# A change to a kernel

A Trainium2 kernel in raw Bass. Each change is traced through the code before it is run; then its result is given, and at the end why.

## The inputs

From the reference program:

~~~python
D_MODEL = 2048
BATCH = 1
SEQ = 256
DEPTH = 1
DILATED_GROUPS = ((128, 1), (512, 4), (2048, 16))
N_ATTN_GROUPS = len(DILATED_GROUPS)
HEADS_PER_GROUP = 4
HEAD_DIM = 128
N_ATTN_HEADS = N_ATTN_GROUPS * HEADS_PER_GROUP
QKV_W = N_ATTN_HEADS * HEAD_DIM
ATTN_OUT = HEADS_PER_GROUP * HEAD_DIM
REL_BUCKETS = 32
REL_MAX_DIST = 2048
D_INNER = 2 * D_MODEL
SSM_HEAD_DIM = 64
SSM_HEADS = D_INNER // SSM_HEAD_DIM
SSM_GROUPS = 8
HEADS_PER_SSM_GROUP = SSM_HEADS // SSM_GROUPS
D_STATE = 128
CONV_K = 4
CHUNK = 128
CONV_DIM = D_INNER + 2 * SSM_GROUPS * D_STATE
D_FF = ((8 * D_MODEL // 3 + 255) // 256) * 256
SPLITS = (QKV_W, QKV_W, QKV_W, D_INNER, CONV_DIM, SSM_HEADS, D_MODEL, D_MODEL)
N_IN = sum(SPLITS)
EPS = 1e-6
BRANCH_WIDTH = D_MODEL // 2
N_BRANCH = 3
PLE_DIM = 256
NORM_EPS = 1e-6
LRU_BLOCK = 64
LRU_BLOCKS = BRANCH_WIDTH // LRU_BLOCK
CONV_WIDTH = 4
LRU_C = 8.0
NSA_HEADS = BRANCH_WIDTH // HEAD_DIM
NSA_KV_HEADS = 2
CMP_BLOCK = 32
CMP_STRIDE = 16
def setup_inputs(seed=0):
    out = dict(first_inputs(seed))
    for name, value in second_inputs(seed + 1).items():
        if name != "x":
            out[name + "_2"] = value
    return out
def setup_inputs(seed=0):
    import zlib
    import numpy as np
    out = dict(_drawn_inputs(seed))
    spreads = {}
    factors = {'b_mod': 3.621,
     'conv_b': 8.0,
     'd_skip': 4.404,
     'ssm_norm_w': 3.161,
     'conv_b_2': 2.744,
     'lru_ba_2': 52.161,
     'lru_bx_2': 22.084,
     'cmp_pos_2': 8.0,
     'nsa_q_gain_2': 8.0,
     'nsa_k_gain_2': 8.0,
     'fox_q_gain_2': 8.0,
     'fox_k_gain_2': 8.0}
    for name, (base, spread) in spreads.items():
        noise = np.random.default_rng([zlib.crc32(name.encode()), seed]).standard_normal(out[name].shape)
        drawn = base * np.exp(spread * noise) if base else spread * noise
        out[name] = jnp.asarray(drawn.astype(out[name].dtype))
    for name, factor in factors.items():
        out[name] = (out[name] * factor).astype(out[name].dtype)
    return out
~~~

## The kernel

This version passes the check below. Parts that the changes do not touch are left out, as marked.

~~~python
from contextlib import ExitStack
import numpy as np
import concourse.bass as bass
from concourse import mybir
F32 = mybir.dt.float32
F32R = mybir.dt.float32r
ALU = mybir.AluOpType
ACT = mybir.ActivationFunctionType
AX = mybir.AxisListType
P = 128
S = 256
D = 2048
DT = D // P
# ... lines 14 to 19 left out
PHASES = [
    ("ple", 2, 8), ("qs", 12, 12), ("qkv", 24, 24), ("dt", 1, 1), ("gs", 16, 16),
    ("ssm0", 40, 40), ("sp0", 16, 16), ("ssm1", 40, 40), ("sp1", 16, 16),
    ("ap", 4, 8), ("ga", 16, 16), ("wo", 16, 16),
    ("fi", 88, 88), ("fo", 64, 16),
    ("lx", 8, 8), ("lg", 8, 8), ("bf", 1, 1), ("nq", 20, 20), ("cmp", 8, 2), ("bra", 24, 32),
    ("ng", 8, 8), ("fx", 24, 24), ("brb", 24, 32), ("fg", 8, 8), ("brc", 24, 32),
    ("w2", 16, 16), ("pg", 16, 16),
]
C0, E0 = {}, {}
_c = _e = 0
for _n, _k, _r in PHASES:
    C0[_n], E0[_n] = _c, _e
    _c, _e = _c + _k, _e + _r
CHUNKS = _c
KFO = 11
NFO = 64
CST = [
    ("c", 16), ("bmod", 96), ("n1", 16), ("n2", 16), ("fin", 16), ("cw", 48 * 4), ("cb", 48),
    ("dtb", 1), ("alog", 1), ("dsk", 32), ("ssmn", 32), ("rel", 12),
    ("b2", 125), ("cw2", 32), ("cb2", 8), ("ba", 8), ("bx", 8), ("lam", 8), ("pos", 64),
# ... lines 41 to 55 left out
def first_and_second_block(nc, w16, w11, wm, cst_d, onehot, xt, pt, wab, cw2, out):
    ctx = ExitStack()
    with ctx:
# ... lines 59 to 61 left out
        def sb(name, shape, offset, dt=F32):
            return nc.alloc_sbuf_tensor_at(name, shape, dt, offset=offset)
# ... lines 64 to 87 left out
        def C(name, a=0, n=1):
            return cst[:, CO[name] + a:CO[name] + a + n]
        def Cd(name, a):
            return cst[:, CO[name] + a:CO[name] + a + 1]
        ident = C("ident", 0, 128)
# ... lines 93 to 108 left out
        qkv = sb("qkv", [P, 36, S], W)
# ... lines 110 to 156 left out
        x2T = sb("x2T", [P, DT, S], W + 49152)
# ... lines 158 to 163 left out
        tm2 = sb("tm2", [P, 4, S], W + 98304)
# ... lines 165 to 178 left out
        nk = sb("nk", [P, 20, S], R2)
# ... lines 180 to 193 left out
        fx = sb("fx", [P, 24, S], R2)
# ... lines 195 to 205 left out
        x1f_d = nc.dram_tensor("x1f_d", [P, DT * S], F32, kind="Internal").ap()
# ... lines 207 to 216 left out
        shaped = sem("shaped")
# ... lines 218 to 234 left out
        acts_ok = sem("acts_ok")
# ... lines 236 to 254 left out
        x1_st, x2_in = sem("x1_st"), sem("x2_in")
# ... lines 256 to 264 left out
        yb_ok = sem("yb_ok")
        zf_ok, gn_mm, gn_ok = sem("zf_ok"), sem("gn_mm"), sem("gn_ok")
        kp_ok, cw2_in, kc_mm, kc_ev = sem("kp_ok"), sem("cw2_in"), sem("kc_mm"), sem("kc_ev")
        hq, hm, hv, hr = sem("head_squares"), sem("head_sum"), sem("head_recip"), sem("head_root")
        hn_ok = sem("head_normed")
        ln_ok = sem("logs_taken")
        hct_mm, hct_ev = sem("hidden_turned"), sem("hidden_moved")
        tm_free = sem("tm_free")
# ... lines 273 to 279 stand in the diff
        YB = (3, 4, 0, 1)
        XT = (1, 5, 3, 4)
        B2, _b = {}, 0
        for name, n in (("lx", 8), ("lg", 8), ("mga", 16), ("bf", 1), ("nq", 20), ("ng", 8), ("mgb", 16),
                        ("fx", 24), ("fg", 8), ("mgc", 16)):
            B2[name] = _b
            _b += n
        NSA_N = [0, 2, 4, 6, 12, 16]
        BATCH = [(kind, 4 * g, q) for g in range(2) for q in (1, 0) for kind in range(3)]
        BATCH += [(3, 4 * g, q) for g in range(2) for q in (1, 0)]
        NSA_B = 12
        RIDES = {b: [2 * b + 2, 2 * b + 3] for b in range(10)} | {10: [22], 11: [23]}
        RIDES |= {NSA_B + b: [4 * b + n for n in range(4)] for b in range(4)}
# ... lines 293 to 306 stand in the diff
                    REGION.append((2 + i, 0))
                elif triple:
                    REGION.append(((e + 1) % 2 if t == 0 else E0[name] % 2, 1 if t == 2 else 0))
# ... lines 310 to 316 stand in the diff
        def acc_of(e):
            bank, half = REGION[e]
            if bank >= 2:
                return pw[:, bank - 2, :]
            return accp[:, bank, :] if WIDE[e] else accp[:, bank, half * S:half * S + S]
        def out_of(n):
            by_dve, count = FREED[n - 1]
            return (summed if by_dve else evac), count
# ... lines 325 to 328 left out
        for n0, c0, k, per in ((8, C0["qkv"] + 2, 16, 1.4), (12, C0["sp0"] + 4, 12, 1), (15, C0["sp1"] + 4, 12, 1), (18, C0["ga"] + 2, 4, 3),
                               (19, C0["wo"] + 2, 4, 2), (20, C0["fi"] + 10, 16, 4)):
            for i in range(k):
                MPIECE.setdefault(c0 + int(i * per), []).append(int(4 * n0) + i)
        MWAIT = {C0["sp0"] + 3: (grp, 5), C0["sp1"] + 3: (grp, 9), C0["fi"] + 3: (used, 2 * C0["fi"])}
# ... lines 334 to 338 left out
        for m in range(32):
            on_dve = m >= 8 and m % 4 < 2
            _d += on_dve
            MBY.append((on_dve, _d, m + 1 - _d))
# ... lines 343 to 356 left out
        def _(sp):
            sp.dma_start(cst[:, :], cst_d).then_inc(cst_in, 16)
            def piece(m):
# ... lines 360 to 363 left out
                if 6 <= m < 32:
                    on_dve, by_dve, by_pe = MBY[m - 6]
                    sp.wait_ge(mod_used_d if on_dve else mod_used, by_dve if on_dve else by_pe)
                b = MORDER[m // 4]
                sp.dma_start(mod_slot(m), wm[one(b), m % 4].rearrange("a p k n -> p (a k) n")).then_inc(mod_landed(m)[0], 16)
            def load(c):
# ... lines 370 to 376 left out
                elif C0["fo"] <= c < C0["lx"]:
                    n = c - C0["fo"]
                    sp.dma_start(raw[:, c % 4, 0:KFO, :], w11[n:n + 1].rearrange("a p k n -> p (a k) n")).then_inc(raw_in[c % 4], 16)
                else:
                    n = c if c < C0["fo"] else c - NFO
# ... lines 382 to 393 left out
            for c in range(C0["qkv"], CHUNKS):
# ... lines 395 to 399 left out
            for n in range(4):
# ... lines 401 to 403 left out
                sp.dma_start(out[:, n * 4 * S:(n + 1) * 4 * S],
                             x2T[:, 4 * n:4 * n + 4, :].rearrange("p k n -> p (k n)")).then_inc(out_st, 16)
# ... lines 406 to 408 left out
        def _(pe):
            def chunk(c, e, rhs, nk=16, start=True, stop=True, after=None):
                if start:
                    pe.wait_ge(*out_of(after or e - 1))
                pe.wait_ge(lo_done, c + 1)
                for k in range(nk):
                    x2 = rhs(k)
                    wh, wl = whi[:, c % 4, k, :], wlo[:, c % 4, k, :]
                    first, last = start and k == 0, stop and k == nk - 1
                    mm = product(acc_of(e), wh, wl, x2, first, last, WIDE[e])
                    if k == 7 or k == nk - 1:
# ... lines 420 to 449 left out
            def leads(c, e, ready, hi, lo, n, rms, quarters_of=None):
                for i in range(4):
                    acc = acc_of(e + i)
                    pe.wait_ge(lo_done, c + i + 1)
                    for k in range(16):
# ... lines 455 to 464 left out
                        elif quarters_of == i and k in (3, 11):
                            mm.then_inc(lead_q, 1)
            def triple(c, e, n, after):
                pe.wait_ge(*out_of(after))
# ... lines 469 to 500 left out
            def halves(c, e, rhs, kts, ms=1, hs=range(2), last=1):
                pe.wait_ge(lo_done, c + 1)
                for h in hs:
                    n = 8 // kts // ms
                    for r in range(n):
                        eh = e + (h * n + r)
                        if eh >= 2:
                            pe.wait_ge(*out_of(eh - 1))
# ... lines 509 to 530 left out
            for q in range(4):
# ... lines 532 to 541 left out
                if q == 0:
                    pe.wait_ge(*out_of(8))
# ... lines 544 to 551 left out
            for c in range(C0["qkv"], C0["gs"]):
                e = E0["qkv"] + c - C0["qkv"]
                chunk(c, e, acts, after={E0["qkv"]: E0["qs"] + 6, E0["qkv"] + 1: E0["qs"] + 8}.get(e))
                if c in MSUM:
                    mod_block(MSUM[c])
            pe.wait_ge(*out_of(E0["qs"] + 12))
            pe.wait_ge(oneh_in, 16)
            pe.wait_ge(mod_ok, 12)
            for g in range(3):
                mm = pe.matmul(pw[0:4, g, :], C("rel", 4 * g, 4)[0:33, :], oneh[0:33, g, :], start=True, stop=True)
# ... lines 562 to 565 left out
            for n in range(6):
                if n >= 2:
                    pe.wait_ge(tp_ev, n - 1)
                for m in range(2):
                    for t in range(2):
                        mm = pe.transpose(pw[:, 4 + n % 2, (2 * m + t) * P:(2 * m + t + 1) * P],
                                          qkv[:, 24 + 2 * n + m, t * P:(t + 1) * P], ident)
                mm.then_inc(tp_mm, 1)
            def logits(u):
                j, q = UNITS[u]
                nk = P * (q + 1)
# ... lines 577 to 581 left out
                for g in range(3):
                    mm = pe.matmul(flat[:, g * S:g * S + nk], qkv[:, 4 * g + j, q * P:(q + 1) * P],
# ... lines 584 to 677 left out
            def opened(h):
                c0, e0 = C0[f"sp{h}"], E0[f"sp{h}"]
                for i in range(3):
                    if i < 2:
                        pe.wait_ge(*out_of(e0 + i - 1))
# ... lines 683 to 713 left out
            for c in range(4):
                pe.wait_ge(lo_done, C0["ap"] + c + 1)
                for h in range(2):
                    e = E0["ap"] + 2 * c + h
                    pe.wait_ge(*out_of(e - 1))
# ... lines 719 to 727 left out
            eight("wo", merged, late(merged, 15, acts_ok, 2))
            leads(C0["fi"], E0["fi"], 0, lambda k: uh2[k // 8][:, k % 8, :], lambda k: ul2[k // 8][:, k % 8, :], SW,
                  lambda: rms_summed(2, S))
            triple(C0["fi"] + 4, E0["fi"] + 4, 1, E0["fi"])
            for c in range(C0["fi"] + 7, C0["fo"]):
                chunk(c, E0["fi"] + c - C0["fi"], acts, after=E0["fi"] + 5 if c == C0["fi"] + 7 else None)
                if c in MSUM:
                    mod_block(MSUM[c])
            def down(i):
                for m in range(2):
                    for q in range(4):
                        rhs = lambda k, q=q: hid2[:, KFO * q + k]
                        if i == 0 and m == 0 and q == 3:
                            rhs = late(rhs, KFO - 1, acts_ok, 4)
                        chunk(C0["fo"] + 4 * m + q + 8 * i, E0["fo"] + m + 2 * i, rhs,
                              nk=KFO, start=q == 0, stop=q == 3)
# ... lines 744 to 752 left out
            def branch_chunk(ph, n):
                c, e = C0["br" + ph] + n, E0["br" + ph] + n // 3 * 4 + n % 3
# ... lines 755 to 757 left out
                def rhs(k):
                    if n == 2 and ph == "a" and k == 0:
                        pe.wait_ge(acts_ok, 7)
                    if n == 2 and ph == "b" and k == 0:
                        pe.wait_ge(yb_ok, 8)
                    if n == 2 and ph == "c":
                        pe.wait_ge(yb_ok, 8 + k + 1)
# ... lines 765 to 768 left out
            triple(C0["lx"] + 4, E0["lx"] + 4, 2, E0["lx"])
# ... lines 770 to 808 left out
            for j in range(8):
# ... lines 810 to 812 left out
                if j % 4 == 0:
                    pe.wait_ge(*out_of(e - 1))
# ... lines 815 to 822 left out
            pe.wait_ge(*out_of(E0["cmp"] + 2))
# ... lines 824 to 836 left out
            transposes([nk[:, n, :] for n in (14, 15, 18, 19)], 6)
            head_sum(6, 30)
            branch_chunk("a", 1)
            def att_logits(b):
# ... lines 841 to 847 left out
                for r in range(4):
# ... lines 849 to 851 left out
                    qq = (fx if kind == 3 else nk)[:, h, q * P:(q + 1) * P]
                    kk = (kcT[:, 15 * kv:15 * kv + 15], nk[:, 12 + kv, 0:n], nk[:, 16 + kv, 0:n], fx[:, 8 + h, 0:n])[kind]
# ... lines 854 to 868 left out
            def att_values(b):
# ... lines 870 to 875 left out
                for r in range(4):
                    o = pw[:, 4, r * P:(r + 1) * P]
                    ts = range(q + 1 if kind else 1)
                    for t in ts:
                        if kind == 0:
                            l, x = vcn[0:15, kv, :], pT2[0:15, b % 2, 2 * r, :]
                        elif kind == 3:
# ... lines 883 to 902 left out
            for c in range(8):
                chunk(C0["ng"] + c, E0["ng"] + c, acts)
            for c in range(25):
                if c < 24:
                    chunk(C0["fx"] + c, E0["fx"] + c, acts)
                if c == 1:
                    pe.wait_ge(zf_ok, 2)
                    pe.wait_ge(aF, 8 + sum(x < NSA_B for x in CLOSED))
                    for t in range(2):
                        mm = pe.transpose(pw[:, 4, t * P:(t + 1) * P], zf[:, t * P:(t + 1) * P], ident)
                    mm.then_inc(gn_mm, 1)
# ... lines 914 to 920 stand in the diff
                branch_chunk("b", n)
            for c in range(8):
                chunk(C0["fg"] + c, E0["fg"] + c, acts)
            for n in range(24):
# ... lines 925 to 927 left out
            sixteen("w2", merged2, late(merged2, 15, acts_ok, 8), {8: lambda: rms_summed(4, S, sqF[:, 0, :])})
            pe.wait_ge(h_ok, 1)
            sixteen("pg", acts, late(acts, 15, h_ok, 2))
        @block.scalar
        def _(act):
            def hi(c):
# ... lines 934 to 938 left out
                k = KFO if C0["fo"] <= c < C0["lx"] else 16
# ... lines 940 to 942 left out
            def take(c, e, out, func=ACT.Copy, n=S, rows=P, **kw):
                act.wait_ge(used, 2 * (c + SHARED[e]) + 2)
                bank, half = REGION[e]
                act.activation(out, accp[0:rows, bank, half * S:half * S + n], func, **kw).then_inc(evac, 1)
# ... lines 947 to 950 left out
            def inverse_root(o, v, t, scale=1.0, bias=None):
                kw = {} if bias is None else {"bias": bias}
# ... lines 953 to 963 left out
            act.activation(cact[:, :], C("c", 0, 16), ACT.Silu).then_inc(cact_ok, 1)
            act.wait_ge(x_in, 16)
            act.activation(sqX[:, 8:16, :], xT[:, 8:16, :], ACT.Square).then_inc(e_sq, 1)
            for n in range(2):
                act.activation(nudge[:, n:n + 1], C("c", n, 1), ACT.Copy).then_inc(silu_d, 1)
            act.activation(nudge[:, 2:3], C("c"), ACT.Copy).then_inc(s0_ev, 1)
# ... lines 970 to 989 left out
            for q in range(4):
# ... lines 991 to 995 left out
                if q == 0:
                    embed_take(1, 1)
                    act.wait_ge(*out_of(8))
# ... lines 999 to 1002 left out
            hi(C0["qkv"])
            for g in range(3):
                act.wait_ge(used, 2 * (C0["qs"] + 9 + g) + 2)
                for i in range(4 * g, 4 * g + 4):
                    act.activation(qkv[:, i, :], QACC[i], ACT.Copy).then_inc(evac, 1)
                if g == 0:
                    hi(C0["qkv"] + 1)
            for c in range(C0["qkv"], C0["dt"]):
# ... lines 1011 to 1017 left out
            act.activation(aneg[0:64, :], C("alog")[0:64, :], ACT.Exp).then_inc(spe, 1)
# ... lines 1019 to 1024 left out
            def gs_take(c):
# ... lines 1026 to 1028 left out
                take(C0["gs"] + c, E0["gs"] + c, gsb[:, c % 8, :], ACT.Sigmoid)
                if c % 4 == 3:
                    n = c // 4
                    act.wait_ge(*out_of(E0["gs"] + c + 1))
# ... lines 1033 to 1045 left out
            def bias(u):
                j, q = UNITS[u]
                nk = P * (q + 1)
                src = bass.AP(tensor=bw_d.tensor, offset=bw_d.offset + j * P * 1536 + 255 - P * q,
                              ap=[[1535, P], [512, 3], [1, nk]])
                act.dma_start(biasT[:, u % 2, :, 0:nk], src).then_inc(bias_in[u % 2], 16)
            gs_take(1)
            act.wait_ge(brow_st, 80)
            bias(0)
# ... lines 1055 to 1058 left out
            for u in range(8):
                if u + 1 < 8:
                    if u:
                        act.wait_ge(aA, u)
                    bias(u + 1)
                j, q = UNITS[u]
                act.wait_ge(aA, u + 1)
                act.activation(lgt[:, u % 2, 0:3, 0:P * (q + 1)], lgt[:, u % 2, 0:3, 0:P * (q + 1)], ACT.Exp,
                               bias=nmx[:, u % 2, 0:1], accum_out=sums[:, u % 2, 0:1]).then_inc(aX, 1)
# ... lines 1068 to 1078 left out
            def group(i, h, gg):
# ... lines 1080 to 1084 left out
                for j in range(10):
# ... lines 1086 to 1088 left out
                    if 1 <= j <= 6:
                        act.wait_ge(conv_d, 6 * g + 2 + j)
                        o = bct[:, gg, j - 1, :] if j <= 2 else xs[:, gg, j - 3, :]
                        act.activation(o, cv[:, (j - 1) % 2, :], ACT.Silu).then_inc(silu_d, 1)
                    if j == 2:
# ... lines 1094 to 1096 left out
                        for r in range(8):
                            for t in range(2):
                                act.activation(dec[:, r, t, :], acb[:, r, t, :], ACT.Relu, scale=-1.0, bias=acn[:, t, one(g * 8 + r)])
# ... lines 1100 to 1108 left out
                    if j < 6:
                        act.wait_ge(conv_d, 6 * g + 1 + j)
                        take(c, e, ub[:, j % 2, 3:259])
# ... lines 1112 to 1114 left out
                    else:
                        if j == 6:
                            act.wait_ge(grp, g + 1)
                        take(c, e, sz[:, j - 6, :], ACT.Silu)
# ... lines 1119 to 1125 left out
            def shape(e, buf, func, **kw):
                act.wait_ge(*out_of(e + 1))
                act.activation(buf, buf, func, **kw).then_inc(shaped, 1)
# ... lines 1129 to 1156 left out
            for i in range(4):
# ... lines 1158 to 1160 left out
                for j in range(4 * i, 4 * i + 4):
# ... lines 1162 to 1164 left out
                    take(C0["ga"] + j, E0["ga"] + j, tm[:, j % 4, :], ACT.Sigmoid)
# ... lines 1166 to 1168 left out
            def unnormed(j):
                act.wait_ge(*out_of(E0["wo"] + j + 1))
                act.activation(sqw[:, j % 2, :], x1[:, j, :], ACT.Square)
                act.activation(uh2[j // 8][:, j % 8, 0:S], x1[:, j, :], ACT.Copy, scale=gain2[:, one(j)]).then_inc(u_hi, 1)
            for j in range(16):
                split_hi(C0["wo"] + j + 1)
                if j:
                    unnormed(j - 1)
            hi(C0["fi"] + 2)
# ... lines 1178 to 1181 left out
            hi(C0["fi"] + 3)
            log_root(2, rstd[:, :], xq[:, 1, :], xq[:, 0, :])
            for n in range(4, 8):
                hi(C0["fi"] + n)
                hi_quarter(n, nx)
            for j in range(2 * FF_T):
                if j >= 6:
                    split_hi(C0["fi"] + j + 1)
                if j % 2 == 0:
                    if j < 4:
                        shape(E0["fi"] + j, tf[:, j, :], ACT.Silu, bias=spl[:, 1 + j:2 + j])
                    else:
                        shape(E0["fi"] + j, tf[:, j % 4, :], ACT.Silu)
# ... lines 1195 to 1199 left out
            def out_tile(n):
                act.wait_ge(*out_of(E0["fo"] + n + 1))
                act.activation(act_hi[:, n, :], xr[:, n % 4, :], ACT.Copy, scale=lcon[:, n // 8, n % 8:n % 8 + 1]).then_inc(u_hi, 1)
                act.dma_start(x1f_d[:, wide(n, S)], xr[:, n % 4, :]).then_inc(x1f_st, 16)
# ... lines 1204 to 1207 left out
            for n in range(16):
                if n < 14:
                    x1_tile(n + 2)
                for q in range(4):
                    split_hi(C0["fo"] + 4 * n + q + 1)
# ... lines 1213 to 1223 left out
                if n == 8:
                    hi(C0["lx"] + 6)
            hi(C0["lx"] + 7)
            def branch_take(ph, n):
# ... lines 1228 to 1249 stand in the diff
                if j >= 6:
                    hi(C0["lg"] + j - 6)
                act.wait_ge(post, j - 2)
                take(C0["lx"] + j, E0["lx"] + j, ub2[:, j % 4, 3:259], ACT.Identity, bias=Cd("b2", B2["lx"] + j))
                if j == 6:
                    log_root(4, root3[:, :], stat[:, 0, :], stat[:, 3, :])
            for j in range(8):
# ... lines 1257 to 1269 left out
                take(c, e, gl[:, j, :], ACT.Silu, bias=C("b2", B2["lg"] + j))
                if j % 4 == 1:
# ... lines 1272 to 1274 left out
                    for t in range(4):
                        act.activation(lr[:, t, :], pw[:, t, 0:S], ACT.Sigmoid, bias=C("ba", 4 * i + t))
                        ins = act.activation(li[:, t, :], pw[:, t, S:2 * S], ACT.Sigmoid, bias=C("bx", 4 * i + t))
# ... lines 1278 to 1282 left out
            take(c, e, zf[:, :], ACT.Identity, bias=C("b2", B2["bf"]))
            hi(C0["nq"] + 1)
            act.wait_ge(*out_of(E0["bf"] + 1))
            act.activation(zf[0:24, :], zf[0:24, :], ACT.Sigmoid).then_inc(zf_ok, 1)
# ... lines 1287 to 1290 left out
            def head_root(n, o, v, t, cols):
# ... lines 1292 to 1295 left out
                act.activation(v, pw[:, 5, 0:cols], ACT.Identity, scale=1.0 / P, bias=spl[:, 7:8]).then_inc(hv, 1)
# ... lines 1297 to 1299 left out
            for c in range(20):
# ... lines 1301 to 1303 left out
                if c - 2 in NSA_N:
                    if c == 2:
                        act.wait_ge(lru_y, 2)
                    act.wait_ge(*out_of(E0["nq"] + c))
                    head_squares(NSA_N.index(c - 2), two(nk, c - 2))
                take(C0["nq"] + c, E0["nq"] + c, nk[:, c, :], ACT.Identity, bias=C("b2", B2["nq"] + c))
            act.dma_start(cw2s[:, :, :, :], cw2).then_inc(cw2_in, 16)
            for j in range(8):
                split_hi(C0["cmp"] + j + 1)
                if j % 4 == 3:
                    c, e = C0["cmp"] + j, E0["cmp"] + j // 4
                    take(c, e, hct[0:30, j // 4, :], ACT.Silu, n=256, rows=30)
# ... lines 1316 to 1330 left out
            def attention(b0, b1, ph):
                for b in range(b0, b1):
# ... lines 1333 to 1336 left out
                    for r in range(4):
                        kw = {"accum_out": sums[:, b % 2, r:r + 1]} if kind else {}
                        ins = act.activation(l[:, r, 0:n], l[:, r, 0:n], ACT.Exp, bias=nmx[:, b % 2, r:r + 1], **kw)
# ... lines 1340 to 1349 left out
                                   ACT.Copy).then_inc(aC, 1)
            attention(0, NSA_B, "a")
            for t in range(8):
                gate_take("ng", t)
                if t == 2:
# ... lines 1355 to 1384 stand in the diff
                split_hi(C0["w2"] + j + 1)
                if j == 3:
                    act.wait_ge(e_in, 16)
                    act.activation(sqF[:, :, :], eT[:, :, :], ACT.Square).then_inc(e_sq, 1)
                if j == 10:
                    root(5, rstd[:, :], sqF[:, 0, :])
            for j in range(16):
                split_hi(C0["pg"] + j + 1)
                shape(E0["pg"] + j, tm2[:, j % 4, :], ACT.Sigmoid)
        @block.vector
        def _(dve):
            def lo(c):
# ... lines 1397 to 1399 left out
                k = KFO if C0["fo"] <= c < C0["lx"] else 16
# ... lines 1401 to 1404 left out
            def add(c, e, out):
                dve.wait_ge(used, 2 * c + 2)
                dve.tensor_reduce(out, acc_of(e).rearrange("p (a n) -> p n a", a=2), AX.X, ALU.add).then_inc(summed, 1)
# ... lines 1408 to 1473 left out
            def mod_finish(n):
                dve.wait_ge(mod_mm, n + 1)
                b = MORDER[n]
                dve.tensor_tensor(modT[:, 4 * b:4 * b + 4], pw[:, 5, 0:4], C("bmod", 4 * b, 4), ALU.add).then_inc(mod_ok, 1)
# ... lines 1478 to 1545 left out
            for q in range(4):
# ... lines 1547 to 1550 left out
                modulate(q, xT, gain1, C("n1", 0, 16), 0, 16)
                low_quarter(q, xT)
                if q == 3:
                    dve.drain().then_inc(acts_ok, 1)
# ... lines 1555 to 1560 left out
            lo(C0["qkv"])
            lo(C0["qkv"] + 1)
            for c in range(C0["qkv"], C0["dt"]):
                split_lo(c + 1)
                ride(c)
                e = E0["qkv"] + c - C0["qkv"]
                add(c, e, qkv[:, 12 + c - C0["qkv"], :])
# ... lines 1568 to 1571 left out
            dve.tensor_scalar(dtr[:, :], dtr[:, :], C("dtb")[0:64, :], None, ALU.add)
            dve.drain()
            dve.wait_ge(*out_of(E0["gs"]))
# ... lines 1575 to 1586 left out
            def biased(u):
                j, q = UNITS[u]
                nk = P * (q + 1)
# ... lines 1590 to 1595 left out
                flat = pw[:, 0:2, :].rearrange("p b n -> p (b n)")[:, 0:768].rearrange("p (g n) -> p g n", g=3)[:, :, 0:nk]
                l = lgt[:, u % 2, 0:3, 0:nk]
                dve.scalar_tensor_tensor(l, flat, ATT_SCALE, biasT[:, u % 2, :, 0:nk], ALU.mult, ALU.add)
# ... lines 1599 to 1647 left out
            def group(i, h, gg):
# ... lines 1649 to 1652 left out
                def convolve(j):
                    dve.wait_ge(*out_of((E0[ph] + 10 * gg + j + 20 * i) + 1))
# ... lines 1655 to 1704 left out
                dve.wait_ge(*out_of((E0[ph] + 10 * gg + 9 + 20 * i) + 1))
# ... lines 1706 to 1738 left out
            dve.tensor_scalar(lcon[:, 0, :], C("lam", 0, 8), -1.0, None, ALU.mult)
# ... lines 1740 to 1746 left out
            def gate_a(m):
                dve.wait_ge(*out_of(E0["ga"] + m + 1))
# ... lines 1749 to 1765 left out
            dve.drain().then_inc(acts_ok, 1)
            def scale_shift(h, t):
                dve.scalar_tensor_tensor(gain2[:, t], modT[:, 64 + t.start:64 + t.stop], 1.0, C("n2", t.start, t.stop - t.start), ALU.add, ALU.mult)
# ... lines 1769 to 1783 left out
            for j in range(16):
                c, e = C0["wo"] + j, E0["wo"] + j
# ... lines 1786 to 1800 left out
            lo(C0["fi"] + 2)
# ... lines 1802 to 1804 left out
            lo(C0["fi"] + 3)
# ... lines 1806 to 1822 left out
            lo(C0["fi"] + 4)
            low_fi(0)
            normed_fi(1)
            lo(C0["fi"] + 5)
            low_fi(1)
            lo(C0["fi"] + 6)
# ... lines 1829 to 1831 left out
            lo(C0["fi"] + 7)
            low_fi(3)
            for j in range(4):
                a = acc_of(E0["fi"] + j)
                dve.wait_ge(used, 2 * (C0["fi"] + j) + 2)
                dve.tensor_tensor(tf[:, j, :], a[:, 0:S], rstd[:, :], ALU.mult)
                dve.tensor_reduce(spl[:, 1 + j:2 + j], a[:, S:S + 2], AX.X, ALU.add).then_inc(summed, 1)
            dve.drain().then_inc(acts_ok, 1)
            def hidden(f):
                dve.wait_ge(shaped, SH0["fi"] + f + 1)
# ... lines 1842 to 1851 left out
            for j in range(2 * FF_T):
                c, e = C0["fi"] + j, E0["fi"] + j
# ... lines 1854 to 1860 left out
                elif j >= 4:
# ... lines 1862 to 1868 left out
            dve.drain().then_inc(acts_ok, 1)
            dve.memset(ssum[:, :, :], 0.0)
            dve.tensor_tensor(lcon[:, 0:2, :].rearrange("p a k -> p (a k)"), C("fin", 0, 16), C("ln2", 0, 16), ALU.mult)
# ... lines 1872 to 1877 left out
            for n in range(16):
                for q in range(4):
                    c = C0["fo"] + 4 * n + q
# ... lines 1881 to 1885 left out
                add_scaled(c, E0["fo"] + n, xr[:, n % 4, :], modT[:, 80 + n:81 + n])
# ... lines 1887 to 1908 left out
            def lead_out(j):
# ... lines 1910 to 1913 left out
                dve.tensor_scalar(u, u, Cd("b2", B2["lx"] + j), None, ALU.add)
# ... lines 1915 to 1938 left out
            for _ in range(2):
                dve.drain().then_inc(acts_ok, 1)
# ... lines 1941 to 1951 left out
            for j in range(8):
                if j >= 3:
                    lo(C0["lg"] + j - 3 if j < 6 else C0["lg"] + 3) if j < 7 else None
                if j >= 4:
                    dve.wait_ge(*out_of(E0["lx"] + j + 1))
# ... lines 1957 to 1960 left out
            for i in range(2):
# ... lines 1962 to 1980 left out
                for t in range(4):
                    g = gl[:, 4 * i + t, :]
                    dve.wait_ge(*out_of(E0["lg"] + 4 * i + t + 1))
                    dve.tensor_tensor(g, g, lt[:, t, :], ALU.mult)
                    dve.drain()
                    ins = pair(yb_hi[:, 4 * i + t, :], yb_lo[:, 4 * i + t, :], g)
                ins.then_inc(lru_y, 1)
                if i == 0:
                    lo(C0["lg"] + 8)
# ... lines 1990 to 2001 stand in the diff
                            dve.drain()
                            dve.tensor_tensor(o if ph == "c" else accM[:, m, :], o, accM[:, m, :], ALU.add)
                        if ph == "c":
                            dve.drain()
                            ins = pair(m2_hi[:, m, :], m2_lo[:, m, :], o)
# ... lines 2007 to 2011 left out
            dve.tensor_scalar(C("gnq"), C("gnq"), ATT_SCALE, None, ALU.mult)
            dve.tensor_scalar(C("gfq"), C("gfq"), ATT_SCALE, None, ALU.mult)
# ... lines 2014 to 2019 left out
            def block_tokens():
                for x in range(2):
                    for v in range(2):
                        src = nk[:, 8 + 2 * x + v, :].rearrange("p (c t) -> p t c", t=16)
                        for r in range(2):
                            dve.tensor_tensor(kp[:, x, 16 * r:16 * r + 16, 15 * v:15 * v + 15], src[:, :, r:r + 15],
                                              C("pos", 32 * x + 16 * r, 16).rearrange("p (t a) -> p t a", a=1).to_broadcast([P, 16, 15]),
# ... lines 2027 to 2030 left out
            for c in range(2, 20):
                split_lo(C0["nq"] + c + 1)
                if c - 3 in NSA_N:
                    n = NSA_N.index(c - 3)
                    head_norm(n, two(nk, c - 3), C("gnq") if n < 4 else C("gnk"))
# ... lines 2036 to 2038 left out
                if c == 12:
                    dve.wait_ge(*out_of(E0["nq"] + 12))
# ... lines 2041 to 2053 left out
            dve.scalar_tensor_tensor(kcT[:, :], kcT[:, :], C("gnk"), kcs[:, 1, :], ALU.mult, ALU.mult)
            dve.drain().then_inc(hn_ok, 1)
            def att_bias(b):
# ... lines 2057 to 2063 left out
                mask = (C("tri", 0, 256) if q else C("tri", 128, 128)) if kind else C("cmask", 15 * q, 15)
# ... lines 2065 to 2073 left out
            def att_scale(b):
# ... lines 2075 to 2079 left out
                if kind == 0:
                    dve.tensor_tensor(l, l, C("cmask", 30 + 15 * q, 15).rearrange("p (a n) -> p a n", a=1).to_broadcast([P, 4, 15]), ALU.mult)
# ... lines 2082 to 2094 left out
            def att_moved(b):
                kind, h0, q = BATCH[b]
                if kind < 2:
                    return
                dve.wait_ge(aO, 8 + b + 1)
# ... lines 2100 to 2106 stand in the diff
                pair(yb_hi[:, t, :], yb_lo[:, t, :], src[:, t, :]).then_inc(yb_ok, 1)
            def attention(b0, b1, ph):
                att_bias(b0)
                for b in range(b0, b1):
                    if b + 1 < b1:
# ... lines 2112 to 2121 left out
            for t in range(8):
                if t != 3:
                    split_lo(C0["ng"] + t + 1)
# ... lines 2125 to 2128 left out
                gated("ng", nk, t)
                if t == 2:
                    split_lo(C0["ng"] + t + 2)
                    softplus(zf[f, :], [sft[f, k, :] for k in (0, 1, 2, 3)], sft[f, 4, :], 4, cut=False)
                    dve.tensor_scalar(sft[f, 4, :], sft[f, 4, :], -1.0, None, ALU.mult)
                    dve.memset(sft[f, 0, :], 1.0)
                    dve.drain()
                    dve.tensor_tensor_scan(zf[f, :], sft[f, 0, :], sft[f, 4, :], 0.0, ALU.mult, ALU.add)
# ... lines 2137 to 2142 stand in the diff
                if 3 <= c < 19 and c % 2:
                    n = (c - 3) // 2
                    head_norm(7 + n, two(fx, 2 * n), C("gfq") if n < 4 else C("gfk"))
            attention(NSA_B, len(BATCH), "b")
            for n in range(16, 24):
                branch_post("b", n)
            for t in range(8):
                split_lo(C0["fg"] + t + 1)
# ... lines 2151 to 2156 stand in the diff
                    for k in range(n // 3 * 2, n // 3 * 2 + 2):
                        dve.scalar_tensor_tensor(x2T[:, k, :], x2T[:, k, :], C("fin", k), root3[:, :], ALU.mult, ALU.mult)
            dve.drain().then_inc(acts_ok, 1)
            for j in range(16):
                c, e = C0["w2"] + j, E0["w2"] + j
# ... lines 2162 to 2172 left out
                add_onto(c, e, x2T[:, j, :])
                dve.drain()
                ins = pair(act_hi[:, j, :], act_lo[:, j, :], x2T[:, j, :])
                if j >= 14:
                    ins.then_inc(h_ok, 1)
            def finish(m):
                o = t3[:, m % 2, :]
                dve.scalar_tensor_tensor(o, eT[:, m, :], C("pleg", m), rstd[:, :], ALU.mult, ALU.mult)
                dve.wait_ge(shaped, SH0["pg"] + m + 1)
                dve.drain()
                dve.tensor_tensor(o, o, tm2[:, m % 4, :], ALU.mult)
                dve.drain()
                dve.tensor_tensor(x2T[:, m, :], x2T[:, m, :], o, ALU.add)
                if m % 4 == 3:
                    dve.drain().then_inc(out_ok, 1)
            for j in range(16):
                c, e = C0["pg"] + j, E0["pg"] + j
                split_lo(c + 1)
                add(c, e, tm2[:, j % 4, :])
# ... lines 2192 to 2194 left out
def tiles(w, kt=16):
    k, m = w.shape
    return w.reshape(k // P // kt, kt, P, m // P, P).transpose(3, 0, 2, 1, 4)
def padded(w, cols):
    out = np.zeros((w.shape[0], cols), w.dtype)
    out[:, :w.shape[1]] = w
# ... lines 2201 to 2203 left out
def feature_major(x):
    return np.ascontiguousarray(x.T.reshape(-1, P, x.shape[0]).transpose(1, 0, 2))
# ... lines 2206 to 2217 left out
def pack(a):
# ... lines 2219 to 2221 left out
    chunks.append(tiles(padded(w_in[:, 14848:14912], P)))
    chunks.append(tiles(w_in[:, 16960:19008]))
    tz, tx = tiles(w_in[:, 4608:8704]), tiles(w_in[:, 8704:14848])
    sp = f("w_ssm_proj")[0]
    for h in range(2):
        for g in range(4 * h, 4 * h + 4):
            chunks += [tx[32 + g:33 + g], tx[40 + g:41 + g], tx[4 * g:4 * g + 4], tz[4 * g:4 * g + 4]]
        chunks.append(tiles(sp[2048 * h:2048 * h + 2048]))
    ap = f("w_attn_proj")[0].reshape(4, P, 4, 4, P)
    chunks.append(ap.transpose(2, 1, 3, 0, 4).reshape(4, 1, P, 16, P))
    chunks.append(tiles(w_in[:, 14912:16960]))
    chunks.append(tiles(f("w_out")[0]))
    ff = tiles(f("w_ffn_in")[0])
    chunks.append(np.stack([ff[0:FF_T], ff[FF_T:]], 1).reshape(2 * FF_T, 1, P, 16, P))
    w2 = f("w_in_2")[0]
    b2 = f("b_in_2")[0]
    o2, at2 = {}, 0
    for name, n in (("lx", 1024), ("lg", 1024), ("q", 1024), ("kv", 1536), ("bg", 24), ("ng", 1024),
                    ("fx", 3072), ("ff", 8), ("fg", 1024), ("mg", 6144)):
        o2[name] = slice(at2, at2 + n)
        at2 += n
    mg = [slice(o2["mg"].start + 2048 * b, o2["mg"].start + 2048 * b + 2048) for b in range(3)]
    def gates(v):
        out = np.zeros(v.shape[:-1] + (P,), v.dtype)
# ... lines 2246 to 2251 left out
    def merged(b):
        gate, proj = tiles(w2[:, mg[b]]), branch(b)
        return np.stack([gate[0::2], gate[1::2], proj[:, None]], 1).reshape(24, 1, P, 16, P)
    hidden = f("cmp_w1_2")[0].reshape(8, 8, P, 256).transpose(0, 2, 1, 3).reshape(8, 1, P, 16, P)
    chunks += [tiles(w2[:, o2["lx"]]), tiles(w2[:, o2["lg"]]),
               tiles(gates(w2)), tiles(w2[:, o2["q"]]), tiles(w2[:, o2["kv"]]), hidden, merged(0),
               tiles(w2[:, o2["ng"]]), tiles(w2[:, o2["fx"]]), merged(1),
               tiles(w2[:, o2["fg"]]), merged(2),
# ... lines 2260 to 2265 left out
    def put(name, v):
        v = np.asarray(v)
        cst[:v.shape[0], CO[name]:CO[name] + v.shape[1]] = v
# ... lines 2269 to 2281 left out
    order = [b2[o2["lx"]], b2[o2["lg"]], b2[mg[0]], gates(b2), b2[o2["q"]], b2[o2["kv"]], b2[o2["ng"]],
             b2[mg[1]], b2[o2["fx"]], b2[o2["fg"]], b2[mg[2]]]
    put("b2", per_tile(np.concatenate(order)))
# ... lines 2285 to 2310 left out
def kernel(**inputs):
# ... lines 2312 to 2317 left out
    args = [nc.dram_tensor(k, arrays[k].shape, _mybir.dt.float32, kind="ExternalInput").ap() for k in _NAMES]
    args.append(nc.dram_tensor("out_dram", (P, DT * S), _mybir.dt.float32, kind="ExternalOutput").ap())
# ... lines 2320 to 2323 left out
~~~

## The check

Each version is built for the chip and then run in the instruction-level simulator with its race detector on. The run must end, and the outputs must be finite and agree with the reference within bounds. A version can fail by a data race, a semaphore race, a deadlock, NaN or inf, wrong values, a read of memory that it has not written, or a refusal by the build. The simulator fills memory that was never written with NaN and refuses most reads of bytes that still belong to an earlier tile.

## Change 1, to the kernel above

~~~diff
--- before.py
+++ after.py
@@ -273,7 +273,7 @@
         p_ok, p_land, h_ok = sem("p_ok"), sem("p_land"), sem("h_ok")
         e_sq, e_st, e_in = sem("squares"), sem("e_stored"), sem("e_loaded")
         SH0, _p = {}, 0
-        for name, n in (("fi", 44), ("pg", 16)):
+        for name, n in (("fi", 44), ("bra", 16), ("ng", 8), ("fx", 24), ("brb", 16), ("fg", 8), ("brc", 16), ("pg", 16)):
             SH0[name] = _p
             _p += n
         NMOD1 = 8
@@ -293,14 +293,14 @@
         CLOSED = [n for n, b in enumerate(BATCH) if b[0] >= 2]
         UNITS = [(j, q) for j in range(4) for q in (1, 0)]
         GS = [[3 + 2 * u, 4 + 2 * u] if u < 5 else [8 + u] for u in range(8)]
-        SUMS = ("qkv", "dt", "sp0", "sp1", "wo", "fi", "fo", "w2", "pg")
+        SUMS = ("qkv", "dt", "sp0", "sp1", "wo", "fi", "fo", "ng", "fx", "fg", "w2", "pg")
         LEADS = ("lx", "fi")
         FREED, WIDE, REGION, SHARED, _n = [], [], [], [], {True: 0, False: 0}
         for name, _, r in PHASES:
             for i in range(r):
                 lead, t = name in LEADS and i < 4, i - 4 if name in LEADS and 4 <= i < 7 else None
                 triple = t is not None
-                by_dve = lead or name in SUMS or name[:2] == "br" and i % 4 >= 2
+                by_dve = lead or name in SUMS or name[:2] == "br"
                 _n[by_dve] += 1
                 e = len(FREED)
                 if lead or name in ("sp0", "sp1") and i == 2:
@@ -310,7 +310,7 @@
                 else:
                     REGION.append((e % 2, 0))
                 SHARED.append(1 if t == 1 else 0)
-                WIDE.append(name in SUMS and not triple and not lead)
+                WIDE.append(name[:2] == "br" and i % 4 < 2 or name in SUMS and not triple and not lead)
                 FREED.append((by_dve, _n[by_dve]))
         QBANKS = (pw[:, 1, :], pw[:, 2, :], accp[:, 0, :], accp[:, 1, :], pw[:, 3, :], pw[:, 4, :])
         QACC = [b[:, wide(h, S)] for b in QBANKS for h in range(2)]
@@ -914,7 +914,7 @@
                 if 2 <= c < 18 and c % 2 == 0:
                     head_sum(6 + c // 2)
                 if c >= 18 and c % 2 == 0:
-                    pe.wait_ge(*out_of(E0["fx"] + c))
+                    pe.wait_ge(shaped, SH0["fx"] + c)
                     transposes([fx[:, c - 2, :], fx[:, c - 1, :]], c // 2 - 1)
             attention(NSA_B, len(BATCH), "b")
             for n in range(16, 24):
@@ -1228,22 +1228,10 @@
                 split_hi(C0["br" + ph] + n + 1)
                 if n % 3 < 2:
                     m = n // 3 * 2 + n % 3
-                    if m >= 4:
-                        act.wait_ge(*out_of(E0["br" + ph] + (m - 4) // 2 * 4 + 2 + m % 2 + 1))
-                    elif m == 0 and ph == "a":
-                        act.wait_ge(acts_ok, 7)
-                    elif m == 0:
-                        act.wait_ge(yb_ok, 8 if ph == "b" else 16)
-                    take(C0["br" + ph] + n, E0["br" + ph] + n // 3 * 4 + n % 3, tm2[:, m % 4, :], ACT.Sigmoid,
-                         bias=C("b2", B2["mg" + ph] + m))
+                    shape(E0["br" + ph] + n // 3 * 4 + n % 3, tm2[:, m % 4, :], ACT.Sigmoid, bias=C("b2", B2["mg" + ph] + m))
             def gate_take(ph, t):
                 split_hi(C0[ph] + t + 1)
-                done = 8 if ph == "fg" else 0
-                if t == 0:
-                    act.wait_ge(*out_of(E0["brb" if ph == "fg" else "bra"] + 32))
-                if t >= 4:
-                    act.wait_ge(yb_ok, done + t - 3)
-                take(C0[ph] + t, E0[ph] + t, tm2[:, t % 4, :], ACT.Silu, bias=C("b2", B2[ph] + t))
+                shape(E0[ph] + t, tm2[:, t % 4, :], ACT.Silu, bias=C("b2", B2[ph] + t))
             act.wait_ge(pad_ok, 1)
             act.dma_start(wabs[:, :, :, :], wab[:, 0:4]).then_inc(wab_in, 16)
             for j in range(4, 8):
@@ -1355,30 +1343,30 @@
                     act.wait_ge(spx, 2)
                     act.activation(sft[32:40, 1, :], sft[32:40, 0, :], ACT.Exp, scale=-1.0).then_inc(spe, 1)
             split_hi(C0["fx"] + 1)
-            act.wait_ge(yb_ok, 8)
             for c in range(25):
                 if 0 < c < 24:
                     split_hi(C0["fx"] + c + 1)
                 if 3 <= c < 19 and c % 2:
                     head_root(7 + (c - 3) // 2, hr_[:, :], hv_[:, :], he_[:, :], 512)
                 if 2 <= c < 18 and c % 2 == 0:
-                    act.wait_ge(*out_of(E0["fx"] + c))
+                    act.wait_ge(shaped, SH0["fx"] + c)
                     head_squares(6 + c // 2, two(fx, c - 2))
                 if c >= 19 and c % 2:
                     copy_out(8 + (c - 19) // 2, vn3[:, :, c - 19:c - 17, :])
                 if c < 24:
-                    take(C0["fx"] + c, E0["fx"] + c, fx[:, c, :], ACT.Identity, bias=C("b2", B2["fx"] + c))
+                    shape(E0["fx"] + c, fx[:, c, :], ACT.Identity, bias=C("b2", B2["fx"] + c))
             copy_out(11, vn3[:, :, 6:8, :])
             attention(NSA_B, len(BATCH), "b")
             for n in range(16, 24):
                 branch_take("b", n)
             for t in range(8):
                 gate_take("fg", t)
-            act.wait_ge(yb_ok, 16)
             act.wait_ge(x1f_st, 256)
-            act.dma_start(x2T[:, :, :].rearrange("p k n -> p (k n)"), x1f_d).then_inc(x2_in, 16)
             for n in range(24):
                 branch_take("c", n)
+                if n == 0:
+                    act.wait_ge(yb_ok, 16)
+                    act.dma_start(x2T[:, :, :].rearrange("p k n -> p (k n)"), x1f_d).then_inc(x2_in, 16)
             act.wait_ge(acts_ok, 8)
             act.dma_start(eT[:, :, :].rearrange("p k n -> p (k n)"), e_d).then_inc(e_in, 16)
             for j in range(16):
@@ -1990,12 +1978,14 @@
             dve.drain().then_inc(acts_ok, 1)
             def branch_post(ph, n):
                 split_lo(C0["br" + ph] + n + 1)
+                if n % 3 < 2:
+                    add(C0["br" + ph] + n, E0["br" + ph] + n // 3 * 4 + n % 3, tm2[:, (n // 3 * 2 + n % 3) % 4, :])
                 if n % 3 == 2:
                     for h in range(2):
                         m = n // 3 * 2 + h
                         e = E0["br" + ph] + n // 3 * 4 + 2 + h
                         o = accM[:, m, :] if ph == "a" else t3[:, h, :]
-                        dve.wait_ge(*out_of(e - 1))
+                        dve.wait_ge(shaped, SH0["br" + ph] + m + 1)
                         dve.wait_ge(used, 2 * (C0["br" + ph] + n) + h + 1)
                         dve.tensor_tensor(o, acc_of(e), tm2[:, m % 4, :], ALU.mult).then_inc(summed, 1)
                         if ph != "a":
@@ -2100,7 +2090,12 @@
                 dve.tensor_copy((fx if kind == 3 else nk)[:, h0:h0 + 4, q * P:(q + 1) * P],
                                 pw[:, 4, :].rearrange("p (r n) -> p r n", r=4)).then_inc(aF, 1)
             def gated(ph, src, t):
-                dve.wait_ge(*out_of(E0[ph] + t + 1))
+                if t < 8:
+                    add(C0[ph] + t, E0[ph] + t, tm2[:, t % 4, :])
+                t -= 1
+                if t < 0:
+                    return
+                dve.wait_ge(shaped, SH0[ph] + t + 1)
                 dve.drain()
                 dve.tensor_tensor(src[:, t, :], src[:, t, :], tm2[:, t % 4, :], ALU.mult)
                 dve.drain()
@@ -2137,6 +2132,9 @@
                     dve.drain().then_inc(zf_ok, 1)
             for c in range(24):
                 split_lo(C0["fx"] + c + 1)
+                if c == 0:
+                    gated("ng", nk, 8)
+                add(C0["fx"] + c, E0["fx"] + c, fx[:, c, :])
                 if c == 3:
                     dve.wait_ge(gn_mm, 2)
                     dve.tensor_copy(cn[:, :, :], pw[:, 4, 0:S].rearrange("p (t n) -> p t n", t=2)[:, :, 32:40]).then_inc(gn_ok, 1)
@@ -2151,6 +2149,8 @@
                 gated("fg", fx, t)
             for n in range(24):
                 branch_post("c", n)
+                if n == 0:
+                    gated("fg", fx, 8)
                 if n == 2:
                     dve.wait_ge(x2_in, 16)
                 if n % 3 == 2:
~~~

### Trace

1. Hunks in the diff's order:
   - `SH0`: bases for `shaped` now run fi 0, bra 44, ng 60, fx 68, brb 92, fg 108, brc 116, pg 132.
   - `SUMS`/`by_dve`/`WIDE`: ng, fx, fg and the gate entries of br* are counted on `summed` and use 512-column accumulators in `accp` banks 0/1.
   - PE, fx loop: waits `shaped` before the V transposes.
   - ACT `branch_take`, `gate_take`: `take` becomes in-place `shape` on `tm2`. The waits on `acts_ok` 7, `yb_ok` and slot release are gone.
   - ACT, fx: `yb_ok` 8 is gone and `shape` works on `fx[:, c, :]`. The x2T load moves into brc n == 0.
   - DVE: `add` into `tm2` or `fx`. `gated` is delayed by one tile, with closing calls at t = 8.

2. Do the semaphore numbers follow issue order? `FREED` counts in PHASES order: cmp, bra, ng, fx, brb, fg, brc, w2, pg. For bra, DVE issues add(n=0) on entry 0, add(n=1) on entry 1, then n=2 sums entries 2 and 3. Trip n=3 adds entry 4, and n=21, 22, 23 give 28, 29, 30 and 31. That is increasing without gaps. After cmp nothing is counted on `evac`, and no printed wait still expects it. `shape` uses `out_of(e + 1)` = `FREED[e]`, the right entry.

3. Is `shaped` consistent? ACT shapes 16 gates per branch (n % 3 < 2 over 24), 8 per gate phase and 24 for fx. Its program order is attention a, ng, fx, brb, fg, brc, pg, the same as the `SH0` list. The m-th gate comes m-th: n=3 gives m=2. DVE waits `SH0 + m + 1`, so for n=2, h=0 it wants 45, met by the first bra gate. The last pg tile wants 132+16 = 148, and all shapes total 44+16+8+24+16+8+16+16 = 148. ACT alone increments it.

4. Precedence in `WIDE`: `name[:2] == "br" and i % 4 < 2 or name in SUMS and ...` makes gates wide and leaves projections narrow. `halves` still writes projections at columns 0:256, and DVE reads `acc_of(e)` at 256 columns. For gates, `chunk` calls `product(..., WIDE[e])` and `add` folds `(a n)` with a=2 over 512 fp32, exactly one bank. The body of `product` is left out; qkv already takes this form with the same `acts`.

5. Can the wider output hit a bank still in use? REGION is `(e % 2, 0)`, and `chunk` waits `out_of(e - 1)` = `FREED[e-2]`, the previous user of the same bank. For bra entry 0 that is cmp entry 0 on `evac`. For entry 2 in `halves` it is `FREED` of entry 0, now DVE's `add`. For entry 4 it is entry 2. The reader always releases the bank before PE writes it, so no PSUM collision or early clear of written bits follows.

6. tm2 slots in branches. m=0..3 fill slots 0..3, and m=4 (n=6) writes slot 0. DVE read slot 0 at n=2, after waiting `shaped`, so ACT's in-place access is over too. The Trainium skill gives VectorE a strict FIFO queue, so the increment of a later add covers the older read. Here the new write follows an older read, but before it DVE waits at n=5 for the `shaped` of m=2, which ACT gives only after add(3), issued behind that read. At n=21, m=14 writes slot 2, whose reader m=10 was at n=17. The removed `(m - 4)` wait is covered.

7. Removed entry waits. `acts_ok` 7: the printed `dve.drain().then_inc(acts_ok, 1)` stands immediately before `def branch_post`, so DVE, now the first writer of tm2, is past it in its own order. `yb_ok` 8 for brb and the `out_of(... + 32)` wait at a gate phase guarded DVE's reads of tm2; the new writes are DVE's own, behind its waits on `shaped` and, in `gated`, its drains. Whether another buffer at W + 98304 has a late ACT or PE reader is left out.

8. `gated` by hand. t=0: add slot 0, then return at t = -1. t=1: add slot 1, process 0 after `shaped` 61. t=4: add slot 0, whose reader ran at t=1. t=7: add slot 3, process 6. The call with 8 skips the add and processes 7 after `shaped` 68. Eight `yb_ok` increments still come per phase. ACT shapes tile 7 without needing the closing call.

9. ng at t=2: ACT waits for add(ng 2), which is inside `gated` and ahead of `split_lo(ng+4)` and `softplus`. ACT then meets `spx` 2, performs Exp, and does `split_hi(ng+4)` at t=3. Its wait for add(ng 3) comes after the Exp that `softplus` needs. The line that raises `spx` is left out; a producer before `gated` is consistent with the old order. No printed cycle appears.

10. fx aliases nk at R2. Could `add` into `fx` destroy nk[7] before its gate? `gated("ng", nk, 8)` stands before `add` at c == 0, so nk[7] is multiplied and packed first. PE's K reads belong to attention a and its V transposes come before it; `att_moved` closes both with `aO` for the last kind-2 batch before ng. ACT's removed `yb_ok` 8 is replaced by its wait on add(fx 0), issued after that pack.

11. fx trips. c=2: ACT waits `shaped` 70, its own shapes 0 and 1, then squares them, then waits add(2). c=3: DVE does `split_lo(4)` and add(3) before `head_norm(7)`. ACT does `split_hi(4)` and `head_root(7)`, needing PE's head_sum at c=2, already reachable. `head_norm` reads tiles after the root, which follows their shapes on ACT.

12. The x2T load: would ACT wait on `yb_ok` 16 for ever? ACT at brc n=0 does `split_hi(1)` and shape(0). DVE does `split_lo(1)`, add(0) into slot 0, then `gated("fg", fx, 8)`, reading slot 3 and giving the sixteenth `yb_ok`. ACT then issues the DMA. DVE needs `x2_in` only at n=2. Had the wait stayed before the loop, it would still be met only after ACT supplied hi(1) (the 1 is the argument of `split_hi`); the new place avoids that cycle. PE's `yb_ok, 8 + k + 1` at n=2 ends at 16, already reached.

13. yb rewrites: `gated("fg")` overwrites yb after DVE passed `used` for brb chunk 23, so PE has finished those projections. The same holds for ng after bra.

14. Rides inside attention: ACT now waits for DVE's add of n. DVE's post n already waited for the high part of ACT's `split_hi` in take n through `split_lo`, so the two now meet in both directions. In batch 0 (rides 2, 3), PE's chunk 3 already needed DVE's post 2 through `FREED`, so DVE posts were already interleaved with PE inside a batch. In batch 1, chunk 5 now needs add(3) and add(4), the same pattern. The exact placement of rides against `att_bias`, `aX` and the copies, and of bra 0 and 1 against the cmp work, is left out. A cycle there can be neither shown nor closed.

15. Operand legality: VectorE reduces one PSUM tensor into fp32 SBUF, and ScalarE reads and writes SBUF with a `[P,1]` bias. Both are allowed.

16. Weighing: counts, slots, banks and the aliased R2 region close. The riskiest new access is `add` into `fx` over nk, closed by `gated("ng", nk, 8)` at c == 0. What remains is a possible three-engine cycle in the unprinted ride or cmp order, or an unseen neighbour of tm2. The printed lines forecast a pass.

Verdict before the run: it passes the check (chance of passing: 77 in 100).

### Result

The version passed the check. It also gave the right result on a Trainium2 chip.

## Why change 1 passed

A near version deadlocked:

~~~text
DeadlockException: Deadlock detected!
simulate(): machine quiescent with 7 timeline(s) still parked — deadlock:
  Core 0: DVE waits for ACT, ACT waits for DVE.
  Core 0: DVE is stuck at I-32400 (TensorTensor, kernel.py:1388): hi_done (Sem104) is 490 and must be >= 491. ACT I-26987 (Activation, kernel.py:940) would add 1, but comes 3 instructions after I-26983, where ACT is stuck; 53 more instructions would add to it.
  Core 0: ACT is stuck at I-26983 (EventSemaphore, just before kernel.py:1366): yb_ok (Sem221) is 15 and must be >= 16. DVE I-32409 (TensorTensor, kernel.py:1408) would add 1, but comes 7 instructions after I-32400, where DVE is stuck.
[cut]
~~~

From that version to this one:

~~~diff
--- before.py
+++ after.py
@@ -1362,9 +1362,10 @@
             for t in range(8):
                 gate_take("fg", t)
-            act.wait_ge(yb_ok, 16)
             act.wait_ge(x1f_st, 256)
-            act.dma_start(x2T[:, :, :].rearrange("p k n -> p (k n)"), x1f_d).then_inc(x2_in, 16)
             for n in range(24):
                 branch_take("c", n)
+                if n == 0:
+                    act.wait_ge(yb_ok, 16)
+                    act.dma_start(x2T[:, :, :].rearrange("p k n -> p (k n)"), x1f_d).then_inc(x2_in, 16)
             act.wait_ge(acts_ok, 8)
             act.dma_start(eT[:, :, :].rearrange("p k n -> p (k n)"), e_d).then_inc(e_in, 16)
~~~

The delayed `gated`, with its closing call after `branch_post("c", 0)`, makes the old place of the x2T load, behind its wait on `yb_ok` 16 before the brc loop, a deadlock. In the kernel before the change, `gated("fg", fx, 7)` processed tile 7 itself. The sixteenth `yb_ok` therefore came inside the fg loop, and an ACT wait ahead of the brc loop could be met.

Now tile 7 is processed by `gated("fg", fx, 8)`, after `branch_post("c", 0)`. That call begins with `split_lo(C0["br" + ph] + n + 1)`, which needs the high part that ACT makes in `branch_take("c", 0)`.

The near version keeps `act.wait_ge(yb_ok, 16)` before the loop, and its message shows the cycle. ACT holds at `yb_ok` 15 of 16. DVE holds at `hi_done` 490 of 491. Its fifteenth `yb_ok` came from `gated("fg", fx, 7)`, so its next wait on `hi_done` is the one in that `split_lo`. The missing `hi_done` increment comes 3 instructions after ACT's wait, and the missing `yb_ok` increment 7 instructions after DVE's stop.

In this version `branch_take("c", n)` runs before the wait at n == 0, so DVE can pass `split_lo`, add gate 0 and finish tile 7. `x2_in` is waited on only at n == 2, after the load is issued. The rule comes from the code's program order and the message: a wait must not precede, on its own queue, work that its producer needs.

The trace in hindsight. The forecast was right. Step 12 decided it: it follows ACT and DVE through brc n == 0 and says of the earlier place that the wait "would still be met only after ACT supplied hi(1)", that is, the high part that ACT makes in `branch_take("c", 0)`, which is the cycle in the near version's message. Step 4 rested on the left-out body of `product`, step 7 on unseen neighbours of tm2, step 9 on the left-out line that raises `spx`, and step 14 on the unprinted ride order. The pass shows no cycle at the last two in the simulator and no fault found there at the first two; the chip run separately gave the right result.

To carry over. When a software-pipelining change delays the last increment of a semaphore past the next phase's first step, recheck every wait for the full count: its own queue must first issue whatever that step needs.
